# A change to a kernel

A Trainium2 kernel in raw Bass. Each change is traced through the code before it is run; then its result is given, and at the end why.

## The inputs

From the reference program:

~~~python
D_MODEL = 1024
BATCH = 1
SEQ = 512
DEPTH = 1
HEAD_DIM = 64
N_HEADS_TOTAL = D_MODEL // HEAD_DIM
A_HEADS = N_HEADS_TOTAL // 4
B_HEADS = 3 * N_HEADS_TOTAL // 8
C_HEADS = N_HEADS_TOTAL - A_HEADS - B_HEADS
C_KV_HEADS = 2
C_GROUP = C_HEADS // C_KV_HEADS
A_QK_DIM = HEAD_DIM // 2
A_V_DIM = HEAD_DIM
MOBA_BLOCK = 256
MOBA_TOPK = 3
MOBA_QCHUNK = 32
WINDOW = 128
DENSE_QBLOCK = 128
ALIBI_MAX = 8.0
A_Q_W = A_HEADS * 2 * A_QK_DIM
A_K_W = A_HEADS * 2 * A_QK_DIM
A_V_W = A_HEADS * A_V_DIM
B_W = B_HEADS * HEAD_DIM
C_Q_W = C_HEADS * HEAD_DIM
C_KV_W = C_KV_HEADS * HEAD_DIM
IN_WIDTH = A_Q_W + A_K_W + A_V_W + 3 * B_W + C_Q_W + 2 * C_KV_W
MIX_WIDTH = A_V_W + B_W + C_Q_W
PEER_HEADS = 8
PEER_NKEYS = 128
PEER_N = PEER_NKEYS * PEER_NKEYS
PEER_TOPK = 16
PEER_QDIM = 256
PEER_CHUNK = 128
N_MOD = 6
EPS = 1e-6
kernel_name = "hymba_diff_moba_swa_peer_adaln"
_drawn_inputs = setup_inputs
def setup_inputs(seed: int = 0) -> dict:
    key = jax.random.key(seed)
    ks = jax.random.split(key, 20)
    f32 = jnp.float32
    D = D_MODEL
    def nrm(k, shape, scale):
        return jax.random.normal(k, shape, f32) * scale
    return {
        "x": nrm(ks[0], (BATCH, SEQ, D), 1.0),
        "c": nrm(ks[1], (BATCH, D), 1.0),
        "norm1_g": 1.0 + nrm(ks[2], (DEPTH, D), 0.02),
        "norm2_g": 1.0 + nrm(ks[3], (DEPTH, D), 0.02),
        "w_ada": nrm(ks[4], (DEPTH, D, N_MOD * D), 0.5 * D ** -0.5),
        "b_ada": nrm(ks[5], (DEPTH, N_MOD * D), 0.02),
        "w_in": nrm(ks[6], (DEPTH, D, IN_WIDTH), D ** -0.5),
        "w_out": nrm(ks[7], (DEPTH, MIX_WIDTH, D), MIX_WIDTH ** -0.5),
        "lam_q1": nrm(ks[8], (DEPTH, A_QK_DIM), 0.1),
        "lam_k1": nrm(ks[9], (DEPTH, A_QK_DIM), 0.1),
        "lam_q2": nrm(ks[10], (DEPTH, A_QK_DIM), 0.1),
        "lam_k2": nrm(ks[11], (DEPTH, A_QK_DIM), 0.1),
        "subln_g": 1.0 + nrm(ks[12], (DEPTH, A_V_DIM), 0.02),
        "sinks": nrm(ks[13], (DEPTH, C_HEADS), 0.5),
        "peer_wq": nrm(ks[14], (DEPTH, D, PEER_HEADS * PEER_QDIM), D ** -0.5),
        "peer_keys": nrm(ks[15], (DEPTH, PEER_HEADS, 2, PEER_NKEYS, PEER_QDIM // 2), (PEER_QDIM // 2) ** -0.5),
        "peer_u": nrm(ks[16], (DEPTH, PEER_N, D), D ** -0.5),
        "peer_v": nrm(ks[17], (DEPTH, PEER_N, D), (PEER_HEADS * PEER_TOPK) ** -0.5),
        "final_g": 1.0 + nrm(ks[18], (D,), 0.02),
    }
def setup_inputs(seed=0):
    import zlib
    import numpy as np
    out = dict(_drawn_inputs(seed))
    spreads = {}
    factors = {'norm1_g': 8.0,
     'norm2_g': 8.0,
     'b_ada': 3.997,
     'lam_q1': 64.0,
     'lam_k1': 64.0,
     'lam_q2': 6.187,
     'lam_k2': 8.0,
     'subln_g': 8.0,
     'sinks': 64.0,
     'peer_wq': 3.691,
     'peer_keys': 3.719,
     'peer_u': 4.102,
     'peer_v': 3.717,
     'final_g': 8.142}
    for name, (base, spread) in spreads.items():
        noise = np.random.default_rng([zlib.crc32(name.encode()), seed]).standard_normal(out[name].shape)
        drawn = base * np.exp(spread * noise) if base else spread * noise
        out[name] = __import__('jax').numpy.asarray(drawn.astype(out[name].dtype))
    for name, factor in factors.items():
        out[name] = (out[name] * factor).astype(out[name].dtype)
    return out
~~~

## The kernel

This version passes the check below. Parts that the changes do not touch are left out, as marked.

~~~python
import numpy as np
import concourse.bass as bass
from concourse import mybir
from contextlib import ExitStack
P = 128
D, S = 1024, 512
KD = D // P
NT = S // P
HD = 64
NA, NB, NCH = 4, 6, 6
CG = NCH // 2
NHEADS = NA + NB + NCH
QK_TILES, V_COLS = 14, 768
IN_TILES = QK_TILES + V_COLS // P
PH, TOPK, NKEYS = 8, 16, 128
NCHUNK = NKEYS
GT = 1
DT = S - GT * P
GB = 32
AHEAD = 8
EPS = 1e-6
LAM_INIT = 0.8 - 0.6
MASKED = -1e30
SLOPES = [2.0 ** (-8.0 * n / NHEADS) for n in range(1, NHEADS + 1)]
def head_plan():
    plan = []
    for h in range(NA):
        maps = [(h // 2, 2 + h // 2, 64 * (h % 2) + 32 * m, 32) for m in range(2)]
        plan.append(("A", maps, 32 ** -0.5, SLOPES[NCH + h], h * HD, None))
    for h in range(NB):
        plan.append(("B", [(4 + h // 2, 7 + h // 2, 64 * (h % 2), 64)], 64 ** -0.5,
                     SLOPES[NCH + NA + h], 256 + h * HD, None))
    for h in range(NCH):
        kv = h // CG
        plan.append(("C", [(10 + h % CG, 13, 64 * kv, 64)], 64 ** -0.5, SLOPES[h], 640 + kv * HD, h))
    return plan
def peer_block_kernel(nc, x, c_col, norm1_col, w_ada, b_ada, w_in, w_out, lam_vecs, subln_row, sinks_row,
                      norm2_row, wq, keys_t, peer_u, peer_v, u_t, final_row, out):
    f32, u32, f32r = mybir.dt.float32, mybir.dt.uint32, mybir.dt.float32r
    ALU, ACT, AX = mybir.AluOpType, mybir.ActivationFunctionType, mybir.AxisListType.X
    ctx = ExitStack()
    with ctx:
        def sb(name, shape, dt=f32):
            return ctx.enter_context(nc.sbuf_tensor(name, shape, dt))
        def sem(name):
            return ctx.enter_context(nc.semaphore(name))
        base = -(-nc.sbuf_base // 32) * 32
        slab = sb("slab", [P, 184 * 256])
        def at(name, kib, shape, dt=f32):
            return nc.alloc_sbuf_tensor_at(name, shape, dt, offset=base + int(kib * 1024))
# ... lines 51 to 64 left out
        a_act = at("a_act", 20, [P, AHEAD, DT])
        y0 = at("y0", 32, [P, D])
        g_in = at("g_in", 36, [P, 2, DT // GB, 4, GB])
        cols = at("cols", 36, [P, 3, DT])
        v_raw = at("v_raw", 48, [P, 2, D])
# ... lines 70 to 76 left out
        g_out = [at("g_out0", 112, [P, P, GB]), at("g_out1", 140, [P, P, GB])]
        hot_j = at("hot_j", 128, [P, 2, 4, P])
        hot_i = at("hot_i", 132, [P, 2, 4, P])
# ... lines 80 to 102 left out
        MAPS = NA + NHEADS
# ... lines 104 to 118 left out
        iota16 = sb("iota16", [P, TOPK])
        iota_k = sb("iota_k", [P, NKEYS])
        stage = sb("stage", [P, 4], u32)
        four = sb("four", [P, 2, 4])
        dots = sb("dots", [P, 2])
        act_g = sb("act_g", [P, 2])
        wgt = sb("wgt", [P, 2])
        late = v_sb[:, :, :].rearrange("p t c -> p (t c)")
# ... lines 127 to 140 left out
        bank = {n: ctx.enter_context(nc.psum_tensor("bank_" + n, [P, 512], f32))
# ... lines 142 to 157 left out
        s_a1, s_hT, s_qk, s_v = sem("mod_cols_ready"), sem("hT_ready"), sem("qk_ready"), sem("v_ready")
# ... lines 159 to 166 left out
        s_stg, s_clear = sem("staged"), sem("slots_cleared")
        s_dot, s_dgelu, s_wgt, s_acc = sem("row_dots"), sem("row_gelus"), sem("row_weights"), sem("row_sums")
        s_hhi, s_hlo = sem("h_hi_ready"), sem("h_lo_ready")
        s_u, s_v = [sem("u_loaded0"), sem("u_loaded1")], [sem("v_loaded0"), sem("v_loaded1")]
        s_uhi, s_ulo, s_vhi, s_vlo = sem("u_hi_ready"), sem("u_lo_ready"), sem("v_hi_ready"), sem("v_lo_ready")
        s_a, s_gelu, s_pw, s_whi, s_w = sem("a_done"), sem("gelu_done"), sem("w_product"), sem("w_hi"), sem("w_ready")
        s_yv = sem("v_product_done")
        s_g = [sem("gates_loaded0"), sem("gates_loaded1")]
        s_four = sem("four_ready")
        s_j, s_i, s_gm, s_gt = sem("hot_j_ready"), sem("hot_i_ready"), sem("gates_made"), sem("gates_taken")
        s_gst = [sem("gates_stored0"), sem("gates_stored1")]
        s_x2, s_f2, s_fs, s_res = sem("x2_ready"), sem("x2_squares"), sem("x2_std"), sem("result_ready")
        gates = nc.dram_tensor("gates", [DT // GB, P, NCHUNK, GB], f32).ap()
        y_bank = [[bank["S0"], bank["S1"]], [bank["S2"], bank["T0"]], [bank["T1"], bank["G"]]]
        def after(eng, s, n):
            if isinstance(n, int) and n < 1:
                return
            eng.wait_ge(s, n)
        def within(i, last=NCHUNK - 1):
            return not isinstance(i, int) or i <= last
        def chunk_loop(eng, body, looped=(1, 14)):
            turns = NCHUNK // AHEAD
            for t in range(looped[0]):
                for c in range(AHEAD):
                    body(t * AHEAD + c, c)
            with eng.Fori(*looped) as t:
                for c in range(AHEAD):
                    body(t * AHEAD + c, c)
            for t in range(looped[1], turns):
                for c in range(AHEAD):
                    body(t * AHEAD + c, c)
        def over(i, c, n):
            return i // n if isinstance(i, int) else (i - c) // n + c // n
        def gate_blocks(eng, tile, body):
            if tile == 0:
                for b in range(4):
                    body(b, b % 2)
            else:
                with eng.Fori(2 * tile, 2 * tile + 2) as two:
                    for b in range(2):
                        body(2 * two + b, b)
        tally = {}
        def done(eng, ins, s):
            tally[s.name] = tally.get(s.name, 0) + 1
            ins.then_inc(s, 1)
            eng.wait_ge(s, tally[s.name])
        plan = head_plan()
        JOBS = [(i, j) for i in range(NT) for j in range(NHEADS)]
# ... lines 215 to 217 left out
        ADA_ORDER = [1, 0, 2, 4, 3, 5]
        ADA_HALVES = [(s, b) for s in ADA_ORDER for b in range(2)]
        N = len(JOBS)
        def key_tiles(i, j):
            return range(max(0, i - 1), i + 1) if plan[j][0] == "C" else range(i + 1)
        block = ctx.enter_context(nc.Block())
        @block.tensor
        def _(pe):
            def take(b, key):
                if fillings[b]:
                    pe.wait_ge(free[b], fillings[b])
                fillings[b] += 1
                turn[key] = (b, fillings[b])
                return bank[b]
            def emptied(key):
                b, n = turn[key]
                pe.wait_ge(free[b], n)
# ... lines 235 to 253 left out
            def mod_row(n):
                ps = take("G", ("row", n))
                pe.wait_ge(s_accd, n + 1)
                pe.matmul(ps[:, :], ones[:, :], mod_acc[:, n % 2, :], start=True, stop=False)
                pe.matmul(ps[:, :], ones[0:1, :], b_half[0:1, n % 2, :], start=False, stop=True)\
                    .then_inc(full["G"], 1)
# ... lines 260 to 286 left out
            def scores(J):
                i, j = JOBS[J]
                kt = key_tiles(i, j)
                for m, (qt, kk, part, rows) in enumerate(plan[j][1]):
                    b = f"S{maps_done[0] % 3}"
                    maps_done[0] += 1
                    ps = take(b, ("s", first_map[J] + m))
                    pe.matmul(ps[:, 0:len(kt) * P], qkT[part:part + rows, qt, i * P:i * P + P],
                              qkT[part:part + rows, kk, kt[0] * P:(kt[-1] + 1) * P],
                              start=True, stop=True).then_inc(full[b], 1)
            def transpose_probs(J):
                i, j = JOBS[J]
                b = f"T{J % 2}"
                ps = take(b, ("pT", J))
                if plan[j][0] == "A":
                    pe.wait_ge(s_comb, i * NA + j + 1)
                else:
                    pe.wait_ge(s_exp, first_map[J] + 1)
                for n, kt in enumerate(key_tiles(i, j)):
                    mm = pe.transpose(ps[:, n * P:n * P + P], Sb[:, first_map[J] % 4, n * P:n * P + P], ident[:, :])
                mm.then_inc(full[b], 1)
# ... lines 308 to 359 left out
            def key_scores(e):
                emptied(("q", e))
                for i in range(NT):
                    ps = take(kb[i], ("sc", e // 4, i)) if e % 4 == 0 else bank[kb[i]]
                    mm = pe.matmul(ps[:, (e % 4) * P:(e % 4) * P + P], qT[:, e % 3, i * P:i * P + P], keys[:, e, :],
                                   start=True, stop=True)
                    if e % 4 == 3:
                        mm.then_inc(full[kb[i]], 1)
                if e % 4 != 3:
                    mm.then_inc(s_qTu, 1)
# ... lines 370 to 381 left out
                if e >= 1:
                    key_scores(e - 1)
            key_scores(2 * PH - 1)
            def a_chunk(i, c):
                if not within(i):
                    return
                ps = bank[f"O{c % 2}"]
                after(pe, s_gelu, i - 1)
                pe.wait_ge(s_uhi, i + 1)
                pe.wait_ge(s_ulo, i + 1)
                q = c % 2
                for k in range(KD):
                    kk = slice(k * P, k * P + P)
                    pe.matmul(ps[:, 0:DT], u_hi[:, q, kk], h_hi[:, k, :], start=(k == 0), stop=False)
                    pe.matmul(ps[:, 0:DT], u_hi[:, q, kk], h_lo[:, k, :], start=False, stop=False)
                    mm = pe.matmul(ps[:, 0:DT], u_lo[:, q, kk], h_hi[:, k, :], start=False, stop=(k == KD - 1))
                mm.then_inc(s_a, 1)
            for i in range(NT):
                b, n = turn[("sc", 3, i)]
                pe.wait_ge(free[b], n)
            for k in range(KD):
                pe.wait_ge(s_hlo, k + 1)
                pe.wait_ge(s_hhi, k + 1)
            for i in range(AHEAD):
                a_chunk(i, i)
            for tile in range(NT - GT):
                ps = take("G", ("cols", tile))
                pe.wait_ge(s_idx, tile + 1)
                for n, m in enumerate((key_f[:, tile + GT, 0, :], key_f[:, tile + GT, 1, :], gate[:, tile + GT, :])):
                    mm = pe.transpose(ps[:, n * P:n * P + P], m, ident[:, :])
                mm.then_inc(full["G"], 1)
                def block_gates(tb, parity):
                    for b in range(GB // 4):
                        B = tb * (GB // 4) + b
                        ps = bank[f"T{b % 2}"]
                        after(pe, s_gt, B - 1)
                        pe.wait_ge(s_j, B + 1)
                        pe.wait_ge(s_i, B + 1)
                        for tok in range(4):
                            mm = pe.matmul(ps[:, tok * P:tok * P + P], hot_j[:, b % 2, tok, :], hot_i[:, b % 2, tok, :],
                                           start=True, stop=True)
                        mm.then_inc(s_gm, 1)
                gate_blocks(pe, tile, block_gates)
            emptied(("cols", NT - GT - 1))
            pe.wait_ge(s_gt, DT // 4)
            def v_chunk(i, c):
                pe.wait_ge(s_w, i + 1)
                pe.wait_ge(s_vlo, i + 1)
                q = c % 2
                first, last = isinstance(i, int) and i == 0, isinstance(i, int) and i == NCHUNK - 1
                for t in range(NT - GT):
                    tt = slice(t * P, t * P + P)
                    for n, (w, v) in enumerate(((w_hi, v_hi), (w_hi, v_lo), (w_lo, v_hi))):
                        for half in range(2):
                            mm = pe.matmul(y_bank[t][half][:, :], w[:, q, tt], v[:, q, half * 512:half * 512 + 512],
                                           start=(first and n == 0), stop=(last and n == 2))
                mm.then_inc(s_yv, 1)
            def both(i, c):
                v_chunk(i, c)
                a_chunk(i + AHEAD, c)
            chunk_loop(pe, both, (1, 15))
        def taken(eng, key):
            b, n = turn[key]
            eng.wait_ge(full[b], n)
            return bank[b]
        def emptied(eng, key):
            b, n = turn[key]
            eng.wait_ge(free[b], n)
        def half_used(eng, n):
            if n < 3:
                eng.wait_ge(s_modu, n + 1)
            else:
                taken(eng, "mod_cols" if n == 3 else ("row", n))
        def freeing(key):
            return free[turn[key][0]]
        def pv_done(eng, J):
            i, j = JOBS[J]
            if j % 8 == 7:
                taken(eng, ("o", i, j // 8))
            else:
                eng.wait_ge(s_pv, J + 1 - (J + 1) // 8)
        def map_bufs_free(eng, m):
            if m >= 4:
                J = max(a for a in range(N) if first_map[a] <= m - 4)
                taken(eng, ("pT", J))
        @block.sync
        def _(sp):
            def ada(n):
                s, b = ADA_HALVES[n]
                if n >= 2:
                    sp.wait_ge(s_accd, n - 1)
                    half_used(sp, n - 2)
                dst = ring_a[:, 4 * (n % 2):4 * (n % 2) + 4, :].rearrange("p a b -> p (a b)")
                at = s * D + b * 512
                sp.dma_start(dst.rearrange("p (k c) -> p k c", k=KD),
                             w_ada[:, at:at + 512].rearrange("(k p) c -> p k c", p=P)).then_inc(s_ada[n % 2], 16)
                sp.dma_start(b_half[0:1, n % 2, :], b_ada[0:1, at:at + 512]).then_inc(s_ada[n % 2], 16)
            def win(e):
                if e >= 8:
                    b, n = turn[("qk", e - 8)]
                    sp.wait_ge(full[b], n)
                sp.dma_start(ring_w[:, e % 8, :], w_in[e]).then_inc(s_win[e % 8], 16)
# ... lines 484 to 506 left out
            sp.dma_start(g1_row[:, :], final_row.partition_broadcast(P)).then_inc(s_fin, 16)
            def load_u(i, c):
                if within(i):
                    after(sp, s_ulo, i - 1)
                    sp.dma_start(u_raw[:, c % 2, :], u_t[bass.ds(i, 1)].rearrange("o p d -> p (o d)"))\
                      .then_inc(s_u[c % 2], 16)
            def load_v(i, c):
                if within(i):
                    after(sp, s_vlo, i - 1)
                    sp.dma_start(v_raw[:, c % 2, :], peer_v[bass.ds(i * P, P), :]).then_inc(s_v[c % 2], 16)
            def load_g(q, parity):
                if within(q, NCHUNK // 4 - 1):
                    after(sp, s_pw, 4 * (q - 1))
                    sp.dma_start(g_in[:, parity, :, :, :].rearrange("p b i t -> p b (i t)"),
                                 gates[:, :, bass.ds(4 * q, 4), :].rearrange("b p i t -> p b (i t)"))\
                      .then_inc(s_g[parity], 16)
            for e in (13, 14, 15):
                b, n = turn[("q", e)]
                sp.wait_ge(full[b], n)
            for i in range(AHEAD + 2):
                load_u(i, i)
            for tile in range(NT - GT):
                def store_gates(tb, parity):
                    sp.wait_ge(s_gt, (tb + 1) * (GB // 4))
                    sp.dma_start(gates[bass.ds(tb, 1)].rearrange("o p i t -> p (o i t)"),
                                 g_out[parity][:, :, :].rearrange("p i t -> p (i t)")).then_inc(s_gst[parity], 16)
                gate_blocks(sp, tile, store_gates)
            for parity in range(2):
                sp.wait_ge(s_gst[parity], 16 * (DT // GB // 2))
            sp.wait_ge(s_idx, NT)
            for q in range(2):
                load_g(q, q)
                load_v(q, q)
            def loads(i, c):
                load_v(i + 2, c)
                load_u(i + AHEAD + 2, c)
                if c % 4 == 3:
                    load_g(over(i, c, 4) + 2, c // 4)
            chunk_loop(sp, loads)
            for i in range(NT):
                sp.wait_ge(s_res, i + 1)
# ... lines 548 to 550 left out
        def _(pool):
# ... lines 552 to 567 left out
            for k in range(KD):
                emptied(pool, ("h2T", k))
                pool.wait_ge(s_hhi, k + 1)
                pool.tensor_tensor(h_lo[:, k, :], hT[:, k, GT * P:S], h_hi[:, k, :].bitcast(f32), ALU.subtract)\
                    .then_inc(s_hlo, 1)
            def split_u(i, c):
                if not within(i):
                    return
                pool.wait_ge(s_uhi, i + 1)
                pool.tensor_tensor(u_lo[:, c % 2, :], u_raw[:, c % 2, :], u_hi[:, c % 2, :].bitcast(f32),
                                   ALU.subtract).then_inc(s_ulo, 1)
            for i in range(AHEAD):
                split_u(i, i)
            for tile in range(NT - GT):
                emptied(pool, ("cols", tile))
                def hot_second(tb, parity):
                    for b in range(GB // 4):
                        B = tb * (GB // 4) + b
                        after(pool, s_gm, B - 1)
                        pool.sem_inc(s_clear, 1)
                        pool.tensor_copy(four[:, b % 2, :], cols[:, 1, bass.ds(tb * GB + 4 * b, 4)]).then_inc(s_four, 1)
                        pool.wait_ge(s_four, B + 1)
                        pool.sem_inc(s_clear, 1)
                        for tok in range(4):
                            ins = pool.tensor_scalar(hot_j[:, b % 2, tok, :], iota_k[:, :],
                                                     four[:, b % 2, tok:tok + 1], None, ALU.is_equal)
                        ins.then_inc(s_j, 1)
                gate_blocks(pool, tile, hot_second)
            def gather(n, c):
                if not within(n):
                    return
                if not isinstance(n, int) or n >= 4:
                    pool.wait_ge(s_dot, n - 3)
                    pool.sem_inc(s_clear, 1)
                    pool.wait_ge(s_acc, n - 3)
                    pool.sem_inc(s_clear, 1)
                pool.tensor_copy(stage[:, c % 4:c % 4 + 1], eidx[:, bass.ds(n, 1)]).then_inc(s_stg, 1)
                pool.wait_ge(s_stg, n + 1)
                pool.sem_inc(s_clear, 1)
                for table, slot in ((peer_u, 2 * (c % 4)), (peer_v, 2 * (c % 4) + 1)):
                    pool.indirect_dma_start(rows[slot][:, :], None, table[:, :],
                                            bass.IndirectOffsetOnAxis(stage[:, c % 4:c % 4 + 1], 0))\
                        .then_inc(s_got[slot], 16)
            pool.wait_ge(s_idx, NT)
            for parity in range(2):
                pool.wait_ge(s_gst[parity], 16 * (DT // GB // 2))
            gather(0, 0)
            gather(1, 1)
            def split_and_gather(i, c):
                split_u(i + AHEAD, c)
                gather(i + 2, c + 2)
            chunk_loop(pool, split_and_gather)
        @block.scalar
        def _(act):
# ... lines 622 to 657 left out
            def take_pT(J):
                n = len(key_tiles(*JOBS[J])) * P
                ps = taken(act, ("pT", J))
                if J >= 2:
                    pv_done(act, J - 2)
                act.activation(pT[:, J % 2, 0:n], ps[:, 0:n], ACT.Copy).then_inc(freeing(("pT", J)), 1)
# ... lines 664 to 688 left out
            def take_scores(g):
                for i in range(NT):
                    ps = taken(act, ("sc", g, i))
                    n = g * NT + i
                    if n >= 8:
                        act.wait_ge(s_scu, n - 7)
                    act.activation(sc[:, n % 8, :], ps[:, :], ACT.Copy).then_inc(freeing(("sc", g, i)), 1)
# ... lines 696 to 707 left out
            def u_high(i, c):
                if not within(i):
                    return
                after(act, s_a, i - 1)
                act.wait_ge(s_u[c % 2], 16 * (over(i, c, 2) + 1))
                act.activation(u_hi[:, c % 2, :], u_raw[:, c % 2, :], ACT.Copy).then_inc(s_uhi, 1)
            def v_high(i, c):
                if not within(i):
                    return
                after(act, s_yv, i - 1)
                act.wait_ge(s_v[c % 2], 16 * (over(i, c, 2) + 1))
                act.activation(v_hi[:, c % 2, :], v_raw[:, c % 2, :], ACT.Copy).then_inc(s_vhi, 1)
            def gelu(i, c):
                if not within(i):
                    return
                after(act, s_pw, i - AHEAD + 1)
                act.wait_ge(s_a, i + 1)
                act.activation(a_act[:, c % AHEAD, :], bank[f"O{c % 2}"][:, 0:DT], ACT.Gelu).then_inc(s_gelu, 1)
            u_high(0, 0)
            for i in range(AHEAD):
                u_high(i + 1, i + 1)
                gelu(i, i)
            for tile in range(NT - GT):
                act.wait_ge(s_gd, tile + 1)
                act.activation(gate[:, tile + GT, :], gate[:, tile + GT, :], ACT.Exp).then_inc(s_ge, 1)
                def take_gates(tb, parity):
                    for b in range(GB // 4):
                        B = tb * (GB // 4) + b
                        if b == 0:
                            after(act, s_gst[parity], 16 * over(tb, parity, 2))
                        act.wait_ge(s_gm, B + 1)
                        act.activation(g_out[parity][:, :, 4 * b:4 * b + 4].rearrange("p i t -> p t i"),
                                       bank[f"T{b % 2}"][:, :].rearrange("p (t i) -> p t i", t=4), ACT.Copy)\
                           .then_inc(s_gt, 1)
                gate_blocks(act, tile, take_gates)
            for tile in range(GT):
                act.wait_ge(s_gd, NT)
                act.activation(gate[:, tile, :], gate[:, tile, :], ACT.Exp).then_inc(s_ge, 1)
            for parity in range(2):
                act.wait_ge(s_gst[parity], 16 * (DT // GB // 2))
            v_high(0, 0)
            def parts(i, c):
                v_high(i + 1, c + 1)
                u_high(i + AHEAD + 1, c + 1)
                gelu(i + AHEAD, c)
                act.wait_ge(s_dot, i + 1)
                after(act, s_wgt, i - 1)
                act.activation(act_g[:, c % 2:c % 2 + 1], dots[:, c % 2:c % 2 + 1], ACT.Gelu).then_inc(s_dgelu, 1)
            chunk_loop(act, parts)
            act.wait_ge(s_f2, 1)
            act.activation(rstd[:, 2 * NT:3 * NT], ss[:, 2 * NT:3 * NT], ACT.Sqrt).then_inc(s_fs, 1)
        @block.vector
        def _(dve):
            def bcast(ap, shape):
                return ap.to_broadcast(shape)
# ... lines 763 to 796 left out
            def mod_row(n):
                ps = taken(dve, ("row", n))
                dst = {2: g1_row, 4: a2_row, 3: sh2_row, 5: g2_row}[ADA_HALVES[n][0]]
                at = slice(512 * ADA_HALVES[n][1], 512 * ADA_HALVES[n][1] + 512)
                if ADA_HALVES[n][0] == 4:
                    ins = dve.scalar_tensor_tensor(out=dst[:, at], in0=ps[:, :], scalar=1.0, in1=dst[:, at],
                                                   op0=ALU.add, op1=ALU.mult)
                else:
                    ins = dve.tensor_copy(dst[:, at], ps[:, :])
                ins.then_inc(freeing(("row", n)), 1)
# ... lines 807 to 884 left out
            def add_mixer(i):
                for half in range(2):
                    at = slice(512 * half, 512 * half + 512)
                    ps = taken(dve, ("y", i, half))
                    dve.tensor_tensor(mod_acc[:, half, :], ps[:, :], g1_row[:, at], ALU.mult)\
                       .then_inc(freeing(("y", i, half)), 1)
                    emptied(dve, ("y", i, half))
                    ins = dve.tensor_tensor(x_sb[:, i, at], x_sb[:, i, at], mod_acc[:, half, :], ALU.add)
                    done(dve, ins, s_x1 if half else s_dv)
# ... lines 894 to 961 left out
            HK = PH * TOPK
            def decode(i):
                pos = topp[:, i, :, :].rearrange("p h k -> p (h k)")
                done(dve, dve.tensor_scalar(side_u[:, 0, :], pos, 4, None, ALU.logical_shift_right), s_dv)
                done(dve, dve.tensor_scalar(side_u[:, 1, :], pos, 15, None, ALU.bitwise_and), s_dv)
                done(dve, dve.tensor_copy(side_f[:, :, :], side_u[:, :, :]), s_dv)
                done(dve, dve.tensor_copy(sif[:, :, :, :], si[:, i, :, :, :]), s_dv)
                for s in range(2):
                    hot = onehot.rearrange("p (a b) -> p a b", b=TOPK)
                    done(dve, dve.tensor_tensor(hot, iota16[:, :].unsqueeze(1).to_broadcast([P, HK, TOPK]),
                                                side_f[:, s, :].unsqueeze(2).to_broadcast([P, HK, TOPK]),
                                                ALU.is_equal), s_dv)
                    for h in range(PH):
                        hot = onehot.rearrange("p (h k a) -> p h k a", k=TOPK, a=TOPK)[:, h, :, :]
                        ins = dve.tensor_tensor(hot, hot, sif[:, h, s, :].unsqueeze(1).to_broadcast([P, TOPK, TOPK]),
                                                ALU.mult)
                        tally[s_dv.name] += 1
                        ins.then_inc(s_dv, 1)
                    dve.wait_ge(s_dv, tally[s_dv.name])
                    done(dve, dve.tensor_reduce(key_f[:, i, s, :], onehot.rearrange("p (a b) -> p a b", b=TOPK),
                                                AX, ALU.add), s_dv)
                if i < GT:
                    done(dve, dve.scalar_tensor_tensor(out=eidx[:, :], in0=key_f[:, i, 0, :], scalar=float(NKEYS),
                                                       in1=key_f[:, i, 1, :], op0=ALU.mult, op1=ALU.add), s_dv)
                gt = gate[:, i, :].rearrange("p (h k) -> p h k", k=TOPK)
                done(dve, dve.tensor_tensor(gt, topv[:, i, :, :], topv[:, i, :, 0:1].to_broadcast([P, PH, TOPK]),
                                            ALU.subtract), s_gd)
                dve.wait_ge(s_ge, tally[s_gd.name])
                done(dve, dve.tensor_reduce(gsum[:, :], gt, AX, ALU.add), s_dv)
                done(dve, dve.reciprocal(gsum[:, :], gsum[:, :]), s_dv)
                done(dve, dve.tensor_tensor(gt, gt, gsum[:, :].unsqueeze(2).to_broadcast([P, PH, TOPK]),
                                            ALU.mult), s_idx)
# ... lines 994 to 996 left out
            for tile in range(NT - GT):
                decode(tile + GT)
                ps = taken(dve, ("cols", tile))
                dve.tensor_copy(cols[:, :, tile * P:tile * P + P], ps[:, 0:3 * P].rearrange("p (a b) -> p a b", b=P))\
                   .then_inc(freeing(("cols", tile)), 1)
                emptied(dve, ("cols", tile))
                def hot_first(tb, parity):
                    for b in range(GB // 4):
                        B = tb * (GB // 4) + b
                        after(dve, s_gm, B - 1)
                        for tok in range(4):
                            n = tb * GB + 4 * b + tok
                            ins = dve.tensor_scalar(hot_i[:, b % 2, tok, :], iota_k[:, :], cols[:, 0, bass.ds(n, 1)],
                                                    cols[:, 2, bass.ds(n, 1)], ALU.is_equal, ALU.mult)
                        ins.then_inc(s_i, 1)
                gate_blocks(dve, tile, hot_first)
            for tile in range(GT):
                decode(tile)
            done(dve, dve.memset(y0[:, :], 0.0), s_dv)
            dve.wait_ge(s_gm, DT // 4)
            for parity in range(2):
                dve.wait_ge(s_gst[parity], 16 * (DT // GB // 2))
            def weigh(i, c):
                dve.wait_ge(s_g[(c // 4) % 2], 16 * (over(i, c, 8) + 1))
                dve.wait_ge(s_gelu, i + 1)
                dve.tensor_tensor(w_f[:, :].rearrange("p (b t) -> p b t", t=GB),
                                  a_act[:, c, :].rearrange("p (b t) -> p b t", t=GB),
                                  g_in[:, (c // 4) % 2, :, c % 4, :], ALU.mult).then_inc(s_pw, 1)
                dve.wait_ge(s_pw, i + 1)
                after(dve, s_yv, i - 1)
                dve.tensor_copy(w_hi[:, c % 2, :], w_f[:, :]).then_inc(s_whi, 1)
                dve.wait_ge(s_whi, i + 1)
                dve.tensor_tensor(w_lo[:, c % 2, :], w_f[:, :], w_hi[:, c % 2, :].bitcast(f32), ALU.subtract)\
                   .then_inc(s_w, 1)
                dve.wait_ge(s_w, i + 1)
            def row_sum(n, c):
                q = slice(c % 2, c % 2 + 1)
                dve.wait_ge(s_dgelu, n + 1)
                dve.tensor_tensor(wgt[:, q], act_g[:, q], gate[:, 0, bass.ds(n, 1)], ALU.mult).then_inc(s_wgt, 1)
                dve.wait_ge(s_wgt, n + 1)
                after(dve, s_acc, n)
                dve.wait_ge(s_got[2 * (c % 4) + 1], 16 * (over(n, c, 4) + 1))
                dve.scalar_tensor_tensor(out=y0[:, :], in0=rows[2 * (c % 4) + 1][:, :], scalar=wgt[:, q], in1=y0[:, :],
                                         op0=ALU.mult, op1=ALU.add).then_inc(s_acc, 1)
            def chunk(i, c):
                weigh(i, c)
                dve.wait_ge(s_vhi, i + 1)
                dve.tensor_tensor(v_lo[:, c % 2, :], v_raw[:, c % 2, :], v_hi[:, c % 2, :].bitcast(f32), ALU.subtract)\
                   .then_inc(s_vlo, 1)
                after(dve, s_dot, i)
                dve.wait_ge(s_got[2 * (c % 4)], 16 * (over(i, c, 4) + 1))
                dve.scalar_tensor_tensor(out=junk[:, :], in0=rows[2 * (c % 4)][:, :], scalar=1.0, in1=h2[:, 0, :],
                                         op0=ALU.mult, op1=ALU.mult, accum_out=dots[:, c % 2:c % 2 + 1])\
                   .then_inc(s_dot, 1)
                if not isinstance(i, int) or i:
                    row_sum(i - 1, c - 1 if c else AHEAD - 1)
# ... lines 1053 to 1076 left out
def kernel(**inputs):
# ... lines 1078 to 1098 left out
    for name, v in data.items():
        v = np.ascontiguousarray(v)
        arrays["in_" + name] = v
        args.append(nc.dram_tensor("in_" + name, v.shape, mybir.dt.from_np(v.dtype), kind="ExternalInput").ap())
    args.append(nc.dram_tensor("out_0", (1, S, D), mybir.dt.float32, kind="ExternalOutput").ap())
# ... lines 1104 to 1106 left out
~~~

## The check

Each version is built for the chip and then run in the instruction-level simulator with its race detector on. The run must end, and the outputs must be finite and agree with the reference within bounds. A version can fail by a data race, a semaphore race, a deadlock, NaN or inf, wrong values, a read of memory that it has not written, or a refusal by the build. The simulator fills memory that was never written with NaN and refuses most reads of bytes that still belong to an earlier tile.

## Change 1, to the kernel above

~~~diff
--- before.py
+++ after.py
@@ -18,6 +18,9 @@
 DT = S - GT * P
 GB = 32
 AHEAD = 8
+SPILL = 40
+EARLY = SPILL + AHEAD
+MAIN = NCHUNK - SPILL
 EPS = 1e-6
 LAM_INIT = 0.8 - 0.6
 MASKED = -1e30
@@ -119,7 +122,6 @@
         iota16 = sb("iota16", [P, TOPK])
         iota_k = sb("iota_k", [P, NKEYS])
         stage = sb("stage", [P, 4], u32)
-        four = sb("four", [P, 2, 4])
         dots = sb("dots", [P, 2])
         act_g = sb("act_g", [P, 2])
         wgt = sb("wgt", [P, 2])
@@ -172,11 +174,12 @@
         s_a, s_gelu, s_pw, s_whi, s_w = sem("a_done"), sem("gelu_done"), sem("w_product"), sem("w_hi"), sem("w_ready")
         s_yv = sem("v_product_done")
         s_g = [sem("gates_loaded0"), sem("gates_loaded1")]
-        s_four = sem("four_ready")
-        s_j, s_i, s_gm, s_gt = sem("hot_j_ready"), sem("hot_i_ready"), sem("gates_made"), sem("gates_taken")
+        s_j, s_gm, s_gt = sem("hot_rows_ready"), sem("gates_made"), sem("gates_taken")
+        s_as, s_al = sem("gelus_stored"), [sem("gelus_loaded0"), sem("gelus_loaded1")]
         s_gst = [sem("gates_stored0"), sem("gates_stored1")]
         s_x2, s_f2, s_fs, s_res = sem("x2_ready"), sem("x2_squares"), sem("x2_std"), sem("result_ready")
         gates = nc.dram_tensor("gates", [DT // GB, P, NCHUNK, GB], f32).ap()
+        spill = nc.dram_tensor("spill", [SPILL // 4, P, 4, DT], f32).ap()
         y_bank = [[bank["S0"], bank["S1"]], [bank["S2"], bank["T0"]], [bank["T1"], bank["G"]]]
         def after(eng, s, n):
             if isinstance(n, int) and n < 1:
@@ -184,27 +187,31 @@
             eng.wait_ge(s, n)
         def within(i, last=NCHUNK - 1):
             return not isinstance(i, int) or i <= last
-        def chunk_loop(eng, body, looped=(1, 14)):
-            turns = NCHUNK // AHEAD
-            for t in range(looped[0]):
-                for c in range(AHEAD):
-                    body(t * AHEAD + c, c)
-            with eng.Fori(*looped) as t:
-                for c in range(AHEAD):
-                    body(t * AHEAD + c, c)
-            for t in range(looped[1], turns):
-                for c in range(AHEAD):
-                    body(t * AHEAD + c, c)
+        def chunk_loop(eng, body, turns=((0, 1), (1, 9), (9, 10), (10, 11), (11, 15), (15, 16))):
+            for first, end in turns:
+                late = first * AHEAD >= MAIN
+                if end - first == 1:
+                    for c in range(AHEAD):
+                        body(first * AHEAD + c, c, late)
+                else:
+                    with eng.Fori(first, end) as t:
+                        for c in range(AHEAD):
+                            body(t * AHEAD + c, c, late)
+        def chunk_of(m, late):
+            if isinstance(m, int):
+                late = m >= MAIN
+            return m - MAIN if late else m + SPILL
         def over(i, c, n):
             return i // n if isinstance(i, int) else (i - c) // n + c // n
         def gate_blocks(eng, tile, body):
             if tile == 0:
                 for b in range(4):
-                    body(b, b % 2)
+                    body(b, b % 2, 16 + 2 * b)
             else:
                 with eng.Fori(2 * tile, 2 * tile + 2) as two:
                     for b in range(2):
-                        body(2 * two + b, b)
+                        body(2 * two + b, b, 4 * two + (16 + 4 * tile + 2 * b))
+        BEFORE = [range(0, 16), range(24, 28), range(36, 40)]
         tally = {}
         def done(eng, ins, s):
             tally[s.name] = tally.get(s.name, 0) + 1
@@ -382,45 +389,47 @@
                 if e >= 1:
                     key_scores(e - 1)
             key_scores(2 * PH - 1)
-            def a_chunk(i, c):
+            def a_chunk(i, c, part=range(KD)):
                 if not within(i):
                     return
                 ps = bank[f"O{c % 2}"]
-                after(pe, s_gelu, i - 1)
-                pe.wait_ge(s_uhi, i + 1)
-                pe.wait_ge(s_ulo, i + 1)
+                if part[0] == 0:
+                    after(pe, s_gelu, i - 1)
+                    pe.wait_ge(s_uhi, i + 1)
+                    pe.wait_ge(s_ulo, i + 1)
                 q = c % 2
-                for k in range(KD):
+                for k in part:
                     kk = slice(k * P, k * P + P)
                     pe.matmul(ps[:, 0:DT], u_hi[:, q, kk], h_hi[:, k, :], start=(k == 0), stop=False)
                     pe.matmul(ps[:, 0:DT], u_hi[:, q, kk], h_lo[:, k, :], start=False, stop=False)
                     mm = pe.matmul(ps[:, 0:DT], u_lo[:, q, kk], h_hi[:, k, :], start=False, stop=(k == KD - 1))
-                mm.then_inc(s_a, 1)
+                if part[-1] == KD - 1:
+                    mm.then_inc(s_a, 1)
             for i in range(NT):
                 b, n = turn[("sc", 3, i)]
                 pe.wait_ge(free[b], n)
             for k in range(KD):
                 pe.wait_ge(s_hlo, k + 1)
                 pe.wait_ge(s_hhi, k + 1)
-            for i in range(AHEAD):
-                a_chunk(i, i)
             for tile in range(NT - GT):
+                for i in BEFORE[tile]:
+                    a_chunk(i, i)
                 ps = take("G", ("cols", tile))
                 pe.wait_ge(s_idx, tile + 1)
                 for n, m in enumerate((key_f[:, tile + GT, 0, :], key_f[:, tile + GT, 1, :], gate[:, tile + GT, :])):
                     mm = pe.transpose(ps[:, n * P:n * P + P], m, ident[:, :])
                 mm.then_inc(full["G"], 1)
-                def block_gates(tb, parity):
+                def block_gates(tb, parity, i):
                     for b in range(GB // 4):
                         B = tb * (GB // 4) + b
                         ps = bank[f"T{b % 2}"]
                         after(pe, s_gt, B - 1)
                         pe.wait_ge(s_j, B + 1)
-                        pe.wait_ge(s_i, B + 1)
                         for tok in range(4):
                             mm = pe.matmul(ps[:, tok * P:tok * P + P], hot_j[:, b % 2, tok, :], hot_i[:, b % 2, tok, :],
                                            start=True, stop=True)
                         mm.then_inc(s_gm, 1)
+                        a_chunk(i + b // 4, 2 * parity + b // 4, range(2 * (b % 4), 2 * (b % 4) + 2))
                 gate_blocks(pe, tile, block_gates)
             emptied(("cols", NT - GT - 1))
             pe.wait_ge(s_gt, DT // 4)
@@ -436,10 +445,11 @@
                             mm = pe.matmul(y_bank[t][half][:, :], w[:, q, tt], v[:, q, half * 512:half * 512 + 512],
                                            start=(first and n == 0), stop=(last and n == 2))
                 mm.then_inc(s_yv, 1)
-            def both(i, c):
-                v_chunk(i, c)
-                a_chunk(i + AHEAD, c)
-            chunk_loop(pe, both, (1, 15))
+            def both(m, c, late):
+                v_chunk(m, c)
+                if not late and not (isinstance(m, int) and m + EARLY >= NCHUNK):
+                    a_chunk(m + EARLY, c)
+            chunk_loop(pe, both, ((0, 1), (1, 10), (10, 11), (11, 15), (15, 16)))
         def taken(eng, key):
             b, n = turn[key]
             eng.wait_ge(full[b], n)
@@ -510,38 +520,41 @@
                     after(sp, s_ulo, i - 1)
                     sp.dma_start(u_raw[:, c % 2, :], u_t[bass.ds(i, 1)].rearrange("o p d -> p (o d)"))\
                       .then_inc(s_u[c % 2], 16)
-            def load_v(i, c):
-                if within(i):
-                    after(sp, s_vlo, i - 1)
-                    sp.dma_start(v_raw[:, c % 2, :], peer_v[bass.ds(i * P, P), :]).then_inc(s_v[c % 2], 16)
-            def load_g(q, parity):
+            def load_v(m, c, late):
+                if within(m):
+                    after(sp, s_vlo, m - 1)
+                    sp.dma_start(v_raw[:, c % 2, :], peer_v[bass.ds(chunk_of(m, late) * P, P), :])\
+                      .then_inc(s_v[c % 2], 16)
+            def load_g(q, parity, late):
                 if within(q, NCHUNK // 4 - 1):
                     after(sp, s_pw, 4 * (q - 1))
                     sp.dma_start(g_in[:, parity, :, :, :].rearrange("p b i t -> p b (i t)"),
-                                 gates[:, :, bass.ds(4 * q, 4), :].rearrange("b p i t -> p b (i t)"))\
+                                 gates[:, :, bass.ds(chunk_of(4 * q, late), 4), :].rearrange("b p i t -> p b (i t)"))\
                       .then_inc(s_g[parity], 16)
+                    if late or (isinstance(q, int) and 4 * q >= MAIN):
+                        sp.dma_start(a_act[:, 4 * parity:4 * parity + 4, :].rearrange("p i t -> p (i t)"),
+                                     spill[bass.ds(q - MAIN // 4, 1)].rearrange("o p i t -> p (o i t)"))\
+                          .then_inc(s_al[parity], 16)
             for e in (13, 14, 15):
                 b, n = turn[("q", e)]
                 sp.wait_ge(full[b], n)
-            for i in range(AHEAD + 2):
-                load_u(i, i)
-            for tile in range(NT - GT):
-                def store_gates(tb, parity):
-                    sp.wait_ge(s_gt, (tb + 1) * (GB // 4))
-                    sp.dma_start(gates[bass.ds(tb, 1)].rearrange("o p i t -> p (o i t)"),
-                                 g_out[parity][:, :, :].rearrange("p i t -> p (i t)")).then_inc(s_gst[parity], 16)
-                gate_blocks(sp, tile, store_gates)
+            load_u(0, 0)
+            load_u(1, 1)
+            with sp.Fori(1, EARLY // 2 + 1) as two:
+                load_u(2 * two, 0)
+                load_u(2 * two + 1, 1)
             for parity in range(2):
                 sp.wait_ge(s_gst[parity], 16 * (DT // GB // 2))
             sp.wait_ge(s_idx, NT)
             for q in range(2):
-                load_g(q, q)
-                load_v(q, q)
-            def loads(i, c):
-                load_v(i + 2, c)
-                load_u(i + AHEAD + 2, c)
+                load_g(q, q, False)
+                load_v(q, q, False)
+            def loads(m, c, late):
+                load_v(m + 2, c, late)
+                if not late:
+                    load_u(m + EARLY + 2, c)
                 if c % 4 == 3:
-                    load_g(over(i, c, 4) + 2, c // 4)
+                    load_g(over(m, c, 4) + 2, c // 4, late)
             chunk_loop(sp, loads)
             for i in range(NT):
                 sp.wait_ge(s_res, i + 1)
@@ -576,23 +589,9 @@
                 pool.wait_ge(s_uhi, i + 1)
                 pool.tensor_tensor(u_lo[:, c % 2, :], u_raw[:, c % 2, :], u_hi[:, c % 2, :].bitcast(f32),
                                    ALU.subtract).then_inc(s_ulo, 1)
-            for i in range(AHEAD):
-                split_u(i, i)
-            for tile in range(NT - GT):
-                emptied(pool, ("cols", tile))
-                def hot_second(tb, parity):
-                    for b in range(GB // 4):
-                        B = tb * (GB // 4) + b
-                        after(pool, s_gm, B - 1)
-                        pool.sem_inc(s_clear, 1)
-                        pool.tensor_copy(four[:, b % 2, :], cols[:, 1, bass.ds(tb * GB + 4 * b, 4)]).then_inc(s_four, 1)
-                        pool.wait_ge(s_four, B + 1)
-                        pool.sem_inc(s_clear, 1)
-                        for tok in range(4):
-                            ins = pool.tensor_scalar(hot_j[:, b % 2, tok, :], iota_k[:, :],
-                                                     four[:, b % 2, tok:tok + 1], None, ALU.is_equal)
-                        ins.then_inc(s_j, 1)
-                gate_blocks(pool, tile, hot_second)
+            with pool.Fori(0, EARLY // 2) as two:
+                split_u(2 * two, 0)
+                split_u(2 * two + 1, 1)
             def gather(n, c):
                 if not within(n):
                     return
@@ -613,9 +612,10 @@
                 pool.wait_ge(s_gst[parity], 16 * (DT // GB // 2))
             gather(0, 0)
             gather(1, 1)
-            def split_and_gather(i, c):
-                split_u(i + AHEAD, c)
-                gather(i + 2, c + 2)
+            def split_and_gather(m, c, late):
+                if not late:
+                    split_u(m + EARLY, c)
+                gather(m + 2, c + 2)
             chunk_loop(pool, split_and_gather)
         @block.scalar
         def _(act):
@@ -717,20 +717,31 @@
                 after(act, s_yv, i - 1)
                 act.wait_ge(s_v[c % 2], 16 * (over(i, c, 2) + 1))
                 act.activation(v_hi[:, c % 2, :], v_raw[:, c % 2, :], ACT.Copy).then_inc(s_vhi, 1)
-            def gelu(i, c):
+            def gelu(i, slot, c, n4):
                 if not within(i):
                     return
-                after(act, s_pw, i - AHEAD + 1)
                 act.wait_ge(s_a, i + 1)
-                act.activation(a_act[:, c % AHEAD, :], bank[f"O{c % 2}"][:, 0:DT], ACT.Gelu).then_inc(s_gelu, 1)
+                act.activation(a_act[:, slot, :], bank[f"O{c % 2}"][:, 0:DT], ACT.Gelu).then_inc(s_gelu, 1)
+            def early(i, c, half, n4):
+                u_high(i + 1, c + 1)
+                if c == 0:
+                    after(act, s_as, 16 * (n4 - 1))
+                gelu(i, bass.ds(4 * half + c, 1), c, n4)
+                if c == 3 and not (isinstance(i, int) and i >= SPILL):
+                    store(half, n4)
+            def store(half, n4):
+                act.wait_ge(s_gelu, 4 * n4 + 4)
+                act.dma_start(spill[bass.ds(n4, 1)].rearrange("o p i t -> p (o i t)"),
+                              a_act[:, bass.ds(4 * half, 4), :].rearrange("p i t -> p (i t)")).then_inc(s_as, 16)
             u_high(0, 0)
-            for i in range(AHEAD):
-                u_high(i + 1, i + 1)
-                gelu(i, i)
             for tile in range(NT - GT):
+                for i in BEFORE[tile]:
+                    early(i, i % 4, (i // 4) % 2, i // 4)
                 act.wait_ge(s_gd, tile + 1)
                 act.activation(gate[:, tile + GT, :], gate[:, tile + GT, :], ACT.Exp).then_inc(s_ge, 1)
-                def take_gates(tb, parity):
+                def take_gates(tb, parity, i):
+                    n4 = (i - 2 * parity) // 4
+                    half = n4 % 2 if isinstance(n4, int) else (n4 * -1 + 8 if tile == 1 else n4 + -10)
                     for b in range(GB // 4):
                         B = tb * (GB // 4) + b
                         if b == 0:
@@ -739,6 +750,17 @@
                         act.activation(g_out[parity][:, :, 4 * b:4 * b + 4].rearrange("p i t -> p t i"),
                                        bank[f"T{b % 2}"][:, :].rearrange("p (t i) -> p t i", t=4), ACT.Copy)\
                            .then_inc(s_gt, 1)
+                        if b % 4 == 3:
+                            c = 2 * parity + b // 4
+                            u_high(i + b // 4 + 1, c + 1)
+                            if c == 0:
+                                after(act, s_as, 4 * (i - 2 * parity) - 16)
+                            gelu(i + b // 4, bass.ds(4 * half + c, 1), c, n4)
+                            if c == 3 and tile < 2:
+                                store(half, n4)
+                    act.wait_ge(s_gt, (tb + 1) * (GB // 4))
+                    act.dma_start(gates[bass.ds(tb, 1)].rearrange("o p i t -> p (o i t)"),
+                                  g_out[parity][:, :, :].rearrange("p i t -> p (i t)")).then_inc(s_gst[parity], 16)
                 gate_blocks(act, tile, take_gates)
             for tile in range(GT):
                 act.wait_ge(s_gd, NT)
@@ -746,12 +768,15 @@
             for parity in range(2):
                 act.wait_ge(s_gst[parity], 16 * (DT // GB // 2))
             v_high(0, 0)
-            def parts(i, c):
-                v_high(i + 1, c + 1)
-                u_high(i + AHEAD + 1, c + 1)
-                gelu(i + AHEAD, c)
-                act.wait_ge(s_dot, i + 1)
-                after(act, s_wgt, i - 1)
+            def parts(m, c, late):
+                v_high(m + 1, c + 1)
+                if not late:
+                    u_high(m + EARLY + 1, c + 1)
+                    if within(m + EARLY):
+                        act.wait_ge(s_pw, m + 1)
+                    gelu(m + EARLY, c, c, None)
+                act.wait_ge(s_dot, m + 1)
+                after(act, s_wgt, m - 1)
                 act.activation(act_g[:, c % 2:c % 2 + 1], dots[:, c % 2:c % 2 + 1], ACT.Gelu).then_inc(s_dgelu, 1)
             chunk_loop(act, parts)
             act.wait_ge(s_f2, 1)
@@ -1000,25 +1025,30 @@
                 dve.tensor_copy(cols[:, :, tile * P:tile * P + P], ps[:, 0:3 * P].rearrange("p (a b) -> p a b", b=P))\
                    .then_inc(freeing(("cols", tile)), 1)
                 emptied(dve, ("cols", tile))
-                def hot_first(tb, parity):
+                def hot_rows(tb, parity, i):
                     for b in range(GB // 4):
                         B = tb * (GB // 4) + b
                         after(dve, s_gm, B - 1)
                         for tok in range(4):
                             n = tb * GB + 4 * b + tok
-                            ins = dve.tensor_scalar(hot_i[:, b % 2, tok, :], iota_k[:, :], cols[:, 0, bass.ds(n, 1)],
-                                                    cols[:, 2, bass.ds(n, 1)], ALU.is_equal, ALU.mult)
-                        ins.then_inc(s_i, 1)
-                gate_blocks(dve, tile, hot_first)
+                            dve.tensor_scalar(hot_i[:, b % 2, tok, :], iota_k[:, :], cols[:, 0, bass.ds(n, 1)],
+                                              cols[:, 2, bass.ds(n, 1)], ALU.is_equal, ALU.mult)
+                            ins = dve.tensor_scalar(hot_j[:, b % 2, tok, :], iota_k[:, :], cols[:, 1, bass.ds(n, 1)],
+                                                    None, ALU.is_equal)
+                        ins.then_inc(s_j, 1)
+                gate_blocks(dve, tile, hot_rows)
             for tile in range(GT):
                 decode(tile)
             done(dve, dve.memset(y0[:, :], 0.0), s_dv)
             dve.wait_ge(s_gm, DT // 4)
             for parity in range(2):
                 dve.wait_ge(s_gst[parity], 16 * (DT // GB // 2))
-            def weigh(i, c):
+            def weigh(i, c, late):
                 dve.wait_ge(s_g[(c // 4) % 2], 16 * (over(i, c, 8) + 1))
-                dve.wait_ge(s_gelu, i + 1)
+                if late:
+                    dve.wait_ge(s_al[c // 4], 2 * (i - c) - 2 * MAIN + 16)
+                else:
+                    dve.wait_ge(s_gelu, i + SPILL + 1)
                 dve.tensor_tensor(w_f[:, :].rearrange("p (b t) -> p b t", t=GB),
                                   a_act[:, c, :].rearrange("p (b t) -> p b t", t=GB),
                                   g_in[:, (c // 4) % 2, :, c % 4, :], ALU.mult).then_inc(s_pw, 1)
@@ -1038,8 +1068,8 @@
                 dve.wait_ge(s_got[2 * (c % 4) + 1], 16 * (over(n, c, 4) + 1))
                 dve.scalar_tensor_tensor(out=y0[:, :], in0=rows[2 * (c % 4) + 1][:, :], scalar=wgt[:, q], in1=y0[:, :],
                                          op0=ALU.mult, op1=ALU.add).then_inc(s_acc, 1)
-            def chunk(i, c):
-                weigh(i, c)
+            def chunk(i, c, late):
+                weigh(i, c, late)
                 dve.wait_ge(s_vhi, i + 1)
                 dve.tensor_tensor(v_lo[:, c % 2, :], v_raw[:, c % 2, :], v_hi[:, c % 2, :].bitcast(f32), ALU.subtract)\
                    .then_inc(s_vlo, 1)
~~~

### Trace

1. The diff, hunk by hunk.
 - Constants: `SPILL`=40, `EARLY`=48, `MAIN`=88.
 - `four`, `s_four` and `s_i` go. `s_as` (one semaphore), `s_al` (a pair) and DRAM `spill` [10,128,4,384] come.
 - `chunk_loop` gets a turn list and a `late` flag. `chunk_of` renumbers chunks. `gate_blocks` passes a chunk index.
 - PE: `a_chunk` is cut into k parts between gate blocks (banks O0/O1 beside T0/T1). It stops after chunk 127.
 - SP: u loads become a loop, gate stores leave, v and gates are renumbered, and spill reloads enter `a_act`.
 - Pool: `hot_second` goes and `split_u` becomes a loop.
 - ACT: `early`, `store`, gate stores and new `a_act` slots.
 - DVE: `hot_j` and `hot_i` together, with a new wait in `weigh`.

2. Do the early chunks cover 0 to 47 once? `BEFORE[0]` gives 0..15. Tile 0 blocks start at 16+2b, giving 16..23. `BEFORE[1]` gives 24..27. Tile 1 has two=2,3: 4*two+20+2b gives 28,30,32,34, two chunks each, so 28..35. `BEFORE[2]` gives 36..39. Tile 2 has two=4,5: 4*two+24+2b gives 40..47. PE and ACT use the same indices, so the count agrees with 48.

3. Can split accumulation in O0/O1 break? For b=0..3 the parts are k 0-1, 2-3, 4-5, 6-7. `start` occurs only at k=0 and `s_a` only at k=7. The T matmuls between use other banks, and the Trainium skill's PSUM page makes the cleared zero region one bank, so O sums survive. Chunk i waits `s_gelu` at i-1, so the gelu of i-2 has emptied its bank.

4. Can PE and ACT lock each other? At b=3 PE ends chunk i. ACT first empties T for b=3, then issues `u_high(i+1)`, which needs `s_a`≥i (chunk i-1 done), then gelu i. PE's next chunk needs `s_uhi`≥i+2, now coming, and `s_ulo` from Pool. Chunk 48's `u_high` comes at i=47. SP loads u 0 and 1, then two=1..24 gives 2..49. Load 49 needs `s_ulo`≥48, and Pool's 24 trips give 48. No cycle.

5. Are the hot rows safe on DVE? `after(dve, s_gm, B - 1)` protects both double buffers. Per token hot_i then hot_j is written, and the last inc on `s_j` comes after all eight in-order instructions. `cols[:, 1, ...]` as pointer scalar was written by DVE and waited through `emptied(dve, ("cols", tile))`. Pool's removed waits guarded only `four` and `hot_j`; `gather` keeps its own `s_idx` and `s_gst` waits. Closed.

6. Is the renumbering right in the main loop? m=0 is chunk 40, m=87 is 127, m=88 is 0, m=127 is 39. `load_v(88)` arises at m=86 with an int, so `chunk_of` gives 0. In the looped turns 11..14, `load_v` reaches 121-88=33. `load_g` at m=83 gives q=22: gates chunk 0 and spill 0. At m=119 q=31: chunks 36..39, spill 9. PE's loop to turn 9 gives at most 79+48=127. Bounds hold.

7. q=22 waits `s_pw`≥84, so m=80..83 in half 0 are consumed; gelus for m+48 end at m=79, and their results were weighed. `weigh` at m=88 needs `s_al[0]`≥16, at m=96 ≥32. Each parity has one load outstanding before its half is consumed. Closed.

8. Is `spill` written before SP reads it? SP never waits on `s_as`. ACT, however, at n4=11 (i=44) waits 4*44-16=160, the count of all ten stores, before it issues tb 11's gate store. SP waits `s_gst[1]`≥96, which includes that store. The order is transitive; closed.

9. Are slots chosen right? Tile 1 has n4=7,8, and -n4+8 gives 1,0. Tile 2 has n4=10,11, and n4-10 gives 0,1. Chunks 40..47 land in slots 0..7, as `weigh` m=0..7 expects.

10. Is a slot's reuse ordered after its spill store? The line is `after(act, s_as, 16 * (n4 - 1))`, with `store` doing `.then_inc(s_as, 16)` for both halves.
 - Chunk 3: store 0 is issued from half 0.
 - Chunk 4, n4=1: the wait is for 0, so none is made.
 - Chunk 7: store 1 is issued from half 1. Nothing has waited for store 0.
 - Chunk 8, n4=2: the wait is `s_as`≥16, then gelu 8 overwrites slot 0.
 Stores 0 and 1 can both be in flight, with 32 increments to come. Can store 1 help satisfy the 16? The Trainium skill's DMA page says each HWDGE DMA's increments arrive per engine, that completion is not FIFO per issuing engine, and that two in-flight DMAs sharing one semaphore let a wait pass before the first has landed. So 16 can be met by a mixture, while store 0 still reads slot 0.

11. Does another wait order store 1 after store 0? `act.wait_ge(s_gelu, 8)` concerns gelus only. The intervening `s_u` and `s_a` waits concern other work. At n4=3 the wait is 32 with stores 1 and 2 issued: same shape. A middle trip, n4=7, waits 96 with stores 5 and 6 open. The last, n4=11, waits 160 with ten stores in total and is unambiguous. In contrast `s_u`, `s_v`, `s_g`, `s_gst` and `s_al` are pairs by parity. Nothing closes the question.

12. Remaining places. Gate stores on ACT wait `s_gt` for the block first, and reuse waits `s_gst[parity]`. Gelu's output `a_act[:, bass.ds(...), :]` is [128,1,384] against a [128,384] PSUM input: equal elements per partition and a legal ScalarE access, though whether the builder wants equal ranks is not settled by the printed lines. SBUF shrinks by `four`.

13. Ranking. The single `s_as` is met first, at chunk 8 on every schedule, as a wait that increments of two unordered DMAs can meet; a data race on slot 0 is its consequence. The rank mismatch is a lesser doubt. The forecast is a semaphore race, unless the checker counts DMAs of one queue as ordered.

Verdict before the run: it fails with a semaphore race (chance of passing: 22 in 100).

### Result

The version failed with a semaphore race.

~~~text
SemaphoreRace: Activation (I-6581) waits for semaphore $219 gelus_stored >= 16, which can be met by Activation (I-6554) (incremented it to 16) and also by Activation (I-6576) (incremented it to 32): on hardware the wait may pass after either.
~~~

## Trying a fix

Step 10 found it: $219 is the single `s_as`. The wait for 16 precedes chunk 8's gelu, I-6554 is store 0 and I-6576 is store 1, bringing 32. Each store must follow its predecessor's completion; loop-dependent halves make one ordered semaphore simpler than a pair. `store` covers every call.

~~~diff
--- before.py
+++ after.py
@@ -732,4 +732,5 @@
             def store(half, n4):
                 act.wait_ge(s_gelu, 4 * n4 + 4)
+                after(act, s_as, 16 * n4)
                 act.dma_start(spill[bass.ds(n4, 1)].rearrange("o p i t -> p (o i t)"),
                               a_act[:, bass.ds(4 * half, 4), :].rearrange("p i t -> p (i t)")).then_inc(s_as, 16)
~~~

Store n4 now starts only after all earlier stores have brought 16*n4, so its increments are ordered after those that the next slot wait counts. The final wait for 160 still covers ten stores and slot reuse. No semaphore or space is added, and the stores need nothing later from ACT, so no cycle appears. The runtime loops past chunk 8 have yet to run and may hold a hidden fault. Chance of passing: 77 in 100.

The patched version passed the check.

The run confirms the `s_as` fault and its cure, with no second fault behind it; the patched version was not run on a chip. It gives up overlap between consecutive spill stores. "Each store must follow its predecessor's completion" is too strong: a semaphore per half would also do, though the runtime `half` makes that awkward. The older slot waits up to n4=10 are now redundant. No other printed place needs mending.

## Why change 1 failed

The rule is the checker's: while a DMA that a wait counts can still be outstanding, an increment that the wait does not count must be ordered after that wait or after the increments it counts. The Trainium skill's DMA page gives the reason: the engines of a DMA add their shares independently. Before the change there were no spill stores, and `after(act, s_pw, i - AHEAD + 1)` protected each slot. A chip could be harmed: gelu 8 may overwrite slot 0 while store 0 still reads it, so wrong values would enter `spill` (not run).

The trace in hindsight. The forecast was right. Steps 10 and 11 decided it. One false aside is in step 5: the removed Pool waits "guarded only `four` and `hot_j`", yet `emptied(pool, ("cols", tile))` also ordered Pool's read of `cols`. That read went with it, so the closure stands. The forecast's reservation about DMAs of one queue is settled: the checker does not count these completions as ordered. Step 12's rank doubt is settled for build and simulator, since the patched version keeps those slot operands.

To carry over. When several DMAs count on one semaphore, list which of them can be outstanding at each wait. If a wait asks for less than all the increments issued and a DMA that it counts can still be outstanding, every increment that it does not count must be ordered after those that it counts, for example by a wait before the later DMA is issued, or must go to another semaphore, such as one per buffer half.
